# A change to a kernel

A Trainium2 kernel in Tile. Each change is traced through the code before it is run; then its result is given, and at the end why.

## The inputs

From the reference program:

~~~python
D_MODEL = 1024
BATCH = 1
SEQ = 2048
DEPTH = 1
N_MIXERS = 2
N_HEADS = 16
HEAD_DIM = D_MODEL // N_HEADS
KV_LATENT = D_MODEL // 4
IDX_HEADS = 8
IDX_DIM = 64
TOPK_MAX = 256
Q_BLOCK = 128
POOL_WINDOWS = (2, 4, 8, 16)
POOL_GROUPS = len(POOL_WINDOWS)
POOL_GROUP_DIM = D_MODEL // POOL_GROUPS
D_FF = -(-(8 * D_MODEL) // (3 * 256)) * 256
Q_COLS = N_HEADS * HEAD_DIM
QIDX_COLS = IDX_HEADS * IDX_DIM
A_IN_DIM = Q_COLS + KV_LATENT + QIDX_COLS + IDX_DIM + IDX_HEADS
N_A_LAYERS = (DEPTH + N_MIXERS - 1) // N_MIXERS
N_B_LAYERS = DEPTH // N_MIXERS
DEEPNORM_ALPHA = (2 * DEPTH) ** 0.25
DEEPNORM_BETA = (8 * DEPTH) ** -0.25
LN_EPS = 1e-5
RMS_EPS = 1e-6
kernel_name = 'hybrid_dsa_pool_deepnorm'
_drawn_inputs = setup_inputs
def setup_inputs(seed: int = 0) -> dict:
    key = jax.random.key(seed)
    ks = jax.random.split(key, 17)
    nrm = jax.random.normal
    f32 = jnp.float32
    d = D_MODEL
    return {
        'x': nrm(ks[0], (BATCH, SEQ, d), f32),
        'a_w_in': nrm(ks[1], (N_A_LAYERS, d, A_IN_DIM), f32) * d ** -0.5,
        'a_w_uk': nrm(ks[2], (N_A_LAYERS, N_HEADS, KV_LATENT, HEAD_DIM), f32) * KV_LATENT ** -0.5,
        'a_w_uv': nrm(ks[3], (N_A_LAYERS, N_HEADS, KV_LATENT, HEAD_DIM), f32) * KV_LATENT ** -0.5,
        'a_kv_norm_g': 1.0 + 0.02 * nrm(ks[4], (N_A_LAYERS, KV_LATENT), f32),
        'a_w_o': nrm(ks[5], (N_A_LAYERS, Q_COLS, d), f32) * (Q_COLS ** -0.5) * DEEPNORM_BETA,
        'b_w_in': nrm(ks[6], (N_B_LAYERS, d, d), f32) * d ** -0.5,
        'b_w_grp': nrm(ks[7], (N_B_LAYERS, POOL_GROUPS, POOL_GROUP_DIM, POOL_GROUP_DIM), f32) * POOL_GROUP_DIM ** -0.5,
        'b_scale': 1.0 + 0.1 * nrm(ks[8], (N_B_LAYERS, d), f32),
        'b_w_o': nrm(ks[9], (N_B_LAYERS, d, d), f32) * (d ** -0.5) * DEEPNORM_BETA,
        'f_w_gu': nrm(ks[10], (DEPTH, d, 2 * D_FF), f32) * d ** -0.5,
        'f_w_down': nrm(ks[11], (DEPTH, D_FF, d), f32) * (D_FF ** -0.5) * DEEPNORM_BETA,
        'ln_mix_g': 1.0 + 0.02 * nrm(ks[12], (DEPTH, d), f32),
        'ln_mix_b': 0.02 * nrm(ks[13], (DEPTH, d), f32),
        'ln_ffn_g': 1.0 + 0.02 * nrm(ks[14], (DEPTH, d), f32),
        'ln_ffn_b': 0.02 * nrm(ks[15], (DEPTH, d), f32),
    }
def setup_inputs(seed=0):
    import zlib
    import numpy as np
    out = dict(_drawn_inputs(seed))
    spreads = {}
    factors = {'a_kv_norm_g': 8.0,
     'ln_mix_g': 2.771,
     'ln_ffn_g': 8.252,
     'ln_ffn_b': 8.229,
     'ln_mix_b': 6.164}
    for name, (base, spread) in spreads.items():
        noise = np.random.default_rng([zlib.crc32(name.encode()), seed]).standard_normal(out[name].shape)
        drawn = base * np.exp(spread * noise) if base else spread * noise
        out[name] = jnp.asarray(drawn.astype(out[name].dtype))
    for name, factor in factors.items():
        out[name] = (out[name] * factor).astype(out[name].dtype)
    return out
~~~

## The kernel

This version passes the check below. Parts that the changes do not touch are left out, as marked.

~~~python
import itertools
import math
from contextlib import ExitStack
import numpy as np
import concourse.bass as bass
import concourse.tile as tile
from concourse import mybir
from concourse.masks import make_identity
F32 = mybir.dt.float32
F32R = mybir.dt.float32r
F16 = mybir.dt.float16
BF16 = mybir.dt.bfloat16
I32 = mybir.dt.int32
U16 = mybir.dt.uint16
AF = mybir.ActivationFunctionType
ALU = mybir.AluOpType
AX = mybir.AxisListType
PSUM = bass.MemoryType.PSUM
DRAM = bass.MemoryType.DRAM
P = 128
D = 1024
T = 2048
KT = D // P
H = 16
HD = 64
NPAIR = H // 2
C = 256
IH = 8
TOPK = 256
DFF = 2816
NFF = DFF // P
NB = T // P
QUART = 512
NQUART = T // QUART
BPQ = QUART // P
ALPHA = 2.0 ** 0.25
NEG = -1.0e30
OFF_Q, OFF_C, OFF_QI, OFF_KI, OFF_WI = 0, 1024, 1280, 1792, 1856
WCOLS = 1056
XB = 8
NHI, NLO = 2, 3
ORDER = "i0 w0 k0 h0 i1 k1 i2 k2 i3 k3 h3 h2 h1".split()
BITS = {0: [(2, 3)], 1: [(4, 5), (6, 7)], 2: [(8, 9), (10, 11)], 3: [(12, 13), (14, 15)]}
SIGNS = {0: [], 1: [], 2: [], 3: []}
def chunks(n):
    assert n <= 1024 and n != 640
    return [(0, n)] if n <= 512 else [(0, 512), (512, n - 512)]
def wide(n):
    if n == 640:
        c = 384
    elif n <= 1024:
        return [(0, n)]
    else:
        c = {1152: 768, 1280: 768, 1408: 896, 1536: 768, 1664: 768, 1792: 896}.get(n, 1024)
    return [(0, c), (c, n - c)]
def trunk(tc, x, w_in, w_uk, w_uv, kv_g, w_o, w_gu, w_down, lm_g, lm_b, lf_g, lf_b, out, stop=99):
    nc = tc.nc
    store = nc.scalar
    es = ExitStack()
    cst = es.enter_context(tc.tile_pool(name="cst", bufs=1))
    dram = es.enter_context(tc.tile_pool(name="dram", bufs=1, space=DRAM))
    class Banks:
        def __init__(self, name, **tags):
            self.tags = tags
            self.name = name
        def __enter__(self):
            self.cm = tc.tile_pool(name=self.name, bufs=1, space=PSUM, reuse_waits="tile")
            self.pool = self.cm.__enter__()
            return self
        def __exit__(self, *a):
            return self.cm.__exit__(*a)
        def __call__(self, tag):
            n, w = self.tags[tag]
            return self.pool.tile([P, 512 * w], F32, name=tag, tag=tag, bufs=n)
    ident = cst.tile([P, P], F32, name="ident")
    make_identity(nc, ident)
    phalf = cst.tile([P, 1], F32, name="phalf")
    nc.vector.memset(phalf, -0.5)
    one = cst.tile([P, 1], F32, name="one")
    nc.vector.memset(one, 1.0)
    qis = dram.tile([2, IH * HD, T], F32, name="qis")
    qs = dram.tile([NPAIR, 2, P, T], F32, name="qs")
    ks = dram.tile([NPAIR, 2, P, T], F32, name="ks")
    vs = dram.tile([T, D], F32, name="vs")
    os_ = dram.tile([NPAIR, P, T], F32, name="os_")
    hs = dram.tile([T, D], F32, name="hs")
    ht = [dram.tile([KT, P, QUART], F32, name=f"ht{q}") for q in range(NQUART)]
    gs = dram.tile([NFF, P, T], F32, name="gs")
    wkv = dram.tile([4, 2, P, D], F32, name="wkv")
    xs = dram.tile([NQUART, KT, 2, P, QUART], F32, name="xs")
    def f(ap):
        return ap.bitcast(F32)
    def split_lo(lo, src, hi, eng=None):
        (eng or nc.vector).tensor_tensor(out=lo, in0=src, in1=f(hi), op=ALU.subtract)
    def rsqrt_small(pool, var, eps, scale, tag):
        v, y, t, z = (pool.tile([P, 1], F32, name=tag + c, tag=tag + c, bufs=3) for c in "vytz")
        nc.vector.tensor_scalar(out=v, in0=var, scalar1=scale, scalar2=eps, op0=ALU.mult, op1=ALU.add)
        nc.gpsimd.tensor_tensor(out=y, in0=v, in1=phalf, op=ALU.pow)
        nc.vector.tensor_tensor(out=t, in0=y, in1=y, op=ALU.mult)
        nc.vector.tensor_tensor(out=t, in0=t, in1=v, op=ALU.mult)
        nc.vector.tensor_scalar(out=t, in0=t, scalar1=-0.5, scalar2=1.5, op0=ALU.mult, op1=ALU.add)
        nc.vector.tensor_tensor(out=z, in0=t, in1=y, op=ALU.mult)
        return z
    def wview(t, dims):
        n = int(np.prod(dims))
        pat = {2: "p (a b) -> p a b", 3: "p (a b c) -> p a b c"}[len(dims)]
        return t[:, :n].rearrange(pat, **dict(zip("abc", dims)))
    def load_split(pool, tag, dims, loads, nraw=2, nhi=NHI, nlo=NLO, cols=WCOLS):
        raw = pool.tile([P, cols], F32, name=tag + "raw", tag=tag + "raw", bufs=nraw)
        hi = pool.tile([P, cols], F32R, name=tag + "hi", tag=tag + "hi", bufs=nhi)
        lo = pool.tile([P, cols], F32R, name=tag + "lo", tag=tag + "lo", bufs=nlo)
        n = int(np.prod(dims))
        for fn, src in loads:
            nc.sync.dma_start(out=fn(wview(raw, dims)), in_=src)
        nc.gpsimd.tensor_scalar(out=hi[:, :n], in0=raw[:, :n], scalar1=1.0, scalar2=1.0, op0=ALU.mult, op1=ALU.mult)
        split_lo(lo[:, :n], raw[:, :n], hi[:, :n], nc.gpsimd)
        return wview(hi, dims), wview(lo, dims)
    def transposed(pool, bk, tag, src, t0, bufs, natbufs=2, nat=None, spill=None):
        his, los = [], []
        for kt in range(KT):
# ... lines 121 to 125 left out
            else:
                xt = pool.tile([P, BPQ, P], F32, name=tag + "n", tag=tag + "n", bufs=natbufs)
# ... lines 128 to 132 left out
            hi = pool.tile([P, QUART], F32R, name=tag + "h", tag=tag + "h", bufs=bufs)
            lo = pool.tile([P, QUART], F32R, name=tag + "l", tag=tag + "l", bufs=bufs)
# ... lines 135 to 142 left out
    def reloaded(pool, tag, src, bufs):
        his, los = [], []
        for kt in range(KT):
            hi = pool.tile([P, QUART], F32R, name=tag + "h", tag=tag + "h", bufs=bufs)
            lo = pool.tile([P, QUART], F32R, name=tag + "l", tag=tag + "l", bufs=bufs)
            nc.sync.dma_start(out=f(hi), in_=src[kt, 0])
            nc.sync.dma_start(out=f(lo), in_=src[kt, 1])
            his.append(hi)
            los.append(lo)
        return his, los
    def mm3(o, terms):
        n = len(terms)
        for i, (lh, ll, rh, rl) in enumerate(terms):
            nc.tensor.matmul(o, lhsT=lh, rhs=rh, start=(i == 0), stop=False)
            nc.tensor.matmul(o, lhsT=lh, rhs=rl, start=False, stop=False)
            nc.tensor.matmul(o, lhsT=ll, rhs=rh, start=False, stop=(i == n - 1))
    w3 = w_in.rearrange("(kt p) c -> p kt c", p=P)
    class at:
        def __init__(self, p):
            self.new = p
        def __enter__(self):
            self.p = tc.cur_priority
            tc.cur_priority = self.new
        def __exit__(self, *a):
            tc.cur_priority = self.p
    def later():
        return at(tc.cur_priority + 1000000)
    mark = {}
    def kv_weights():
        for i, w in enumerate((w_uk, w_uv)):
            u3 = w.rearrange("h (kt p) d -> p kt h d", p=P)
            for g in range(2):
                raw, hi, lo = S[7 + g][:, :D], S[9][:, :D].bitcast(F32R), S[10][:, :D].bitcast(F32R)
                for k in range(2):
                    nc.sync.dma_start(out=wview(raw, (2, 8, HD))[:, k], in_=u3[:, k, 8 * g:8 * g + 8, :])
                nc.scalar.copy(hi, raw)
                split_lo(lo, raw, hi)
                store.dma_start(out=wkv[2 * i + g, 0], in_=f(hi))
                store.dma_start(out=wkv[2 * i + g, 1], in_=f(lo))
    def kv_load(pp, i):
        hi = pp.tile([P, WCOLS], F32R, name="whi", tag="whi", bufs=NHI)
        lo = pp.tile([P, WCOLS], F32R, name="wlo", tag="wlo", bufs=NLO)
        nc.sync.dma_start(out=f(hi)[:, :D], in_=wkv[i, 0])
        nc.sync.dma_start(out=f(lo)[:, :D], in_=wkv[i, 1])
        return wview(hi, (2, 8, HD)), wview(lo, (2, 8, HD))
    def evac(pp, o, scale, dst, tok):
        raw = pp.tile([P, QUART], F32, name="evr", tag="evr", bufs=2)
        hi = pp.tile([P, QUART], F32R, name="evh", tag="evh", bufs=2)
        lo = pp.tile([P, QUART], F32R, name="evl", tag="evl", bufs=2)
        nc.scalar.activation(raw, o, AF.Copy, scale=scale)
        nc.scalar.copy(hi, raw)
        nc.gpsimd.tensor_tensor(out=lo, in0=raw, in1=f(hi), op=ALU.subtract)
        store.dma_start(out=dst[0, :, tok], in_=f(hi))
        store.dma_start(out=dst[1, :, tok], in_=f(lo))
    def proj_tile(pp, bk, xx, loads):
        xh, xl = xx
        wh, wl = load_split(pp, "w", (KT, P), loads)
        o = bk("mm")
        mm3(o, [(wh[:, k, :], wl[:, k, :], xh[k], xl[k]) for k in range(KT)])
        return o
    def index_part(pp, bk, st, t):
        t0 = t * QUART
# ... lines 205 to 211 left out
        kh = pp.tile([P, QUART], F32R, name="kh", tag="evh", bufs=2)
# ... lines 213 to 222 left out
        cth = pp.tile([P, 2, QUART], F32R, name="cth")
        ctl = pp.tile([P, 2, QUART], F32R, name="ctl")
        st["ct"] = cth, ctl
        for a in range(BPQ):
# ... lines 227 to 231 left out
            sq = pp.tile([P, C], F32, name="sq", tag="cn", bufs=2)
            ss = pp.tile([P, 1], F32, name="ss", tag="ss", bufs=4)
            nc.scalar.activation(sq, cb[:, :C], AF.Square, accum_out=ss)
            rs = rsqrt_small(pp, ss, 1e-6, 1.0 / C, "rms")
            cn = pp.tile([P, C], F32, name="cn", tag="cn", bufs=2)
# ... lines 237 to 244 left out
    def scores(pp, bk, st, b):
        q0 = b * P
        wi = st["wi"][b]
        for h in range(IH):
            if h % 4 == 0:
                qd = pp.tile([P, 2, 4, P], F32R, name="qd", tag="qd", bufs=2)
# ... lines 251 to 254 left out
            for (w0, wn) in wide((b + 1) * P):
# ... lines 256 to 259 left out
                rl = pp.tile([P, 1024], F32, name="rl", tag="rl", bufs=2)
# ... lines 261 to 267 left out
        nc.gpsimd.affine_select(out=dg, in_=dg, pattern=[[-1, P]], compare_op=ALU.is_ge, fill=NEG, base=0, channel_multiplier=1)
    def heads_part(pp, bk, st, t, xx):
        t0 = t * QUART
        tok = slice(t0, t0 + QUART)
        if xx is None:
            xx = reloaded(pp, "x", xs[t], XB)
        for j in range(NPAIR):
            o = proj_tile(pp, bk, xx, [(lambda v: v, w3[:, :, j * P:(j + 1) * P])])
            evac(pp, o, 0.125, qs[j], tok)
    def kv_part(pp, bk, st, t):
        t0 = t * QUART
# ... lines 279 to 287 left out
        for g in range(2):
            wh, wl = kv_load(pp, 2 + g)
            for a in range(BPQ):
# ... lines 291 to 293 left out
                ve = pp.tile([P, 512], F32, name="ve", tag="evl", bufs=2)
                nc.scalar.copy(ve, o)
                store.dma_start(out=vs[t0 + a * P:t0 + (a + 1) * P, g * 512:(g + 1) * 512], in_=ve)
    def small(tk, tag, dt=F32, m=1, bufs=2):
        return tk.tile([P, m], dt, name=tag, tag=tag, bufs=bufs)
    def col(t, i):
        return t[:, i:i + 1]
    def topk_bits(tk, grp):
        n = len(grp)
        u = []
        for b in grp:
            L = (b + 1) * P
            v = tk.tile([P, T], BF16, name="v16", tag="v16", bufs=4)
# ... lines 307 to 309 left out
        ft = tk.tile([P, T], F32, name="ft", tag="ft", bufs=1)
        def count(data, thr):
            for i, b in enumerate(grp):
                L = (b + 1) * P
                nc.vector.tensor_scalar(out=ft.bitcast(data[i].dtype)[:, :L], in0=data[i][:, :L], scalar1=col(thr, i), scalar2=None,
                                        op0=ALU.is_ge, op1=ALU.add, accum_out=col(cnt, i))
# ... lines 316 to 334 left out
        lo = []
        for i, b in enumerate(grp):
            L = (b + 1) * P
            nc.vector.tensor_scalar(out=ft[:, :L], in0=S[b], scalar1=col(basef, i), scalar2=col(topf, i), op0=ALU.max, op1=ALU.min)
            v = tk.tile([P, T], U16, name="u16", tag="v16", bufs=4)
# ... lines 340 to 351 left out
    def topk_signs(tk, b):
        L = (b + 1) * P
        ps_ = tk.tile([P, T], BF16, name="sj", tag="v16", bufs=4)
        sm, g = small(tk, "ssum", bufs=4), small(tk, "sg", I32, bufs=4)
        nf = small(tk, "nf", I32, bufs=4)
        def signs(bias):
            nc.scalar.activation(ps_[:, :L], S[b], AF.Sign, bias=bias, accum_out=sm)
# ... lines 359 to 367 left out
        ft = tk.tile([P, T], F32, name="ft", tag="ft", bufs=1)
        fb, sgn, lo, hi, lo2, thr = (small(tk, "t" + k, I32) for k in ("fb", "sgn", "lo", "hi", "lo2", "thr"))
# ... lines 370 to 385 left out
    def select(tk, b, thr, ft):
        L = (b + 1) * P
        nthr, sgn, neq, r = (small(tk, "s" + k) for k in ("nthr", "sgn", "neq", "r"))
        nc.vector.tensor_scalar(out=nthr, in0=thr, scalar1=-1.0, scalar2=None, op0=ALU.mult)
        s = tk.tile([P, T], BF16, name="s", tag="v16", bufs=4)
        u = tk.tile([P, T], BF16, name="u", tag="v16", bufs=4)
# ... lines 392 to 399 left out
    def attention(ap, bk, qlo, nk, nsm):
        part = max(w for b in range(qlo // P, nk // P) for _, w in wide((b + 1) * P))
        pcopy = nc.scalar.copy if nk < T else nc.any.tensor_copy
        for j in range(NPAIR):
            mark["pair"] = tc.cur_priority
            kk = []
            for e in range(2):
                kt_ = ap.tile([P, nk], F32R, name="kk", tag="kk", bufs=4)
# ... lines 408 to 410 left out
            vv = ap.tile([P, nk // P, P], F32, name="vv", tag="vv", bufs=2)
            nc.sync.dma_start(out=vv, in_=vs[0:nk, j * P:(j + 1) * P].rearrange("(a p) c -> p a c", p=P))
            for g in range((nk - qlo) // 256):
# ... lines 414 to 416 left out
                su = ap.tile([P, 2, 2, 2], F32, name="su", tag="su", bufs=2)
                rsum = ap.tile([P, 4], F32, name="rsum", tag="rsum", bufs=2)
                for e in range(2):
                    slope = float(np.float32(2.0 ** (-8.0 * (2 * j + e + 1) / H)))
                    qd = ap.tile([P, 2, 256], F32R, name="aqd", tag="aqd", bufs=4)
                    for r in range(2):
                        nc.sync.dma_start(out=f(qd)[r * HD:(r + 1) * HD], in_=qs[j, :, e * HD:(e + 1) * HD, q0:q0 + 256].rearrange("c d t -> d c t"))
                    for i in range(2):
                        b = b0 + i
                        L = (b + 1) * P
                        mx = ap.tile([P, 2], F32, name="mx", tag="mx", bufs=4)
                        nm = ap.tile([P, 1], F32, name="nm", tag="nm", bufs=4)
                        ws = wide(L)
                        pr[e, i] = []
                        for wi_, (w0, wn) in enumerate(ws):
                            bh = ap.tile([P, part], F32, name="bh", tag="bh", bufs=3)
                            nc.gpsimd.tensor_scalar(out=bh[:, :wn], in0=S[b][:, w0:w0 + wn], scalar1=slope, scalar2=1.0, op0=ALU.mult, op1=ALU.mult)
                            sm = ap.tile([P, part], F32, name="sm", tag="sm", bufs=nsm)
# ... lines 435 to 453 left out
                def prob(e, i, kb):
                    for (w0, wn, sm) in pr[e, i]:
                        if w0 <= kb * P < w0 + wn:
                            return sm[:, kb * P - w0:(kb + 1) * P - w0]
                ob = bk("oc")
                for kb2 in range(0, b0 + 2, 2):
                    for e in range(2):
                        tp = bk("tp")
                        last = kb2 == b0
                        for k in range(2):
                            for i in range(2):
                                if last and k == 1 and i == 0:
                                    continue
                                at = (k * 2 + i) * P
                                nc.tensor.transpose(tp[:, at:at + P], prob(e, i, kb2 + k), ident)
                        pt = ap.tile([P, 512], F32, name="pt", tag="pt", bufs=6)
                        if last:
                            pcopy(pt[:, 0:256], tp[:, 0:256])
                            pcopy(pt[:, 384:512], tp[:, 384:512])
                        else:
                            pcopy(pt, tp)
                        for k in range(2):
                            kb = kb2 + k
                            lo_ = P if (last and k == 1) else 0
                            nc.tensor.matmul(ob[e * HD:(e + 1) * HD, lo_:256], lhsT=vv[:, kb, e * HD:(e + 1) * HD],
                                             rhs=pt[:, k * 256 + lo_:(k + 1) * 256], start=(kb == 0), stop=(kb == b0 + 1))
                rb = bk("tp")
                for i in range(2):
                    rr = ap.tile([P, 2, HD], F32, name="rr", tag="rr", bufs=2)
                    nc.vector.tensor_copy(rr, rsum[:, 2 * i:2 * i + 2].rearrange("p (e o) -> p e o", o=1).broadcast_to([P, 2, HD]))
                    nc.tensor.transpose(rb[:, i * P:(i + 1) * P], rr.rearrange("p e d -> p (e d)"), ident)
                rt = ap.tile([P, 256], F32, name="rt", tag="rt", bufs=2)
                nc.scalar.copy(rt, rb[:, :256])
                of = ap.tile([P, 256], F32, name="of", tag="of", bufs=2)
                nc.vector.tensor_tensor(out=of, in0=ob[:, :256], in1=rt, op=ALU.mult)
                store.dma_start(out=os_[j, :, q0:q0 + 256], in_=of)
    def ln_consts(pool, g, b, tag):
        gt = pool.tile([P, D], F32, name=tag + "g")
        bt = pool.tile([P, D], F32, name=tag + "b")
        nc.sync.dma_start(out=gt, in_=g[0:1, :].broadcast_to([P, D]))
        nc.sync.dma_start(out=bt, in_=b[0:1, :].broadcast_to([P, D]))
        return gt, bt
    def layer_norm(pool, parts, gt, bt, tag):
        st = pool.tile([P, 2, 6], F32, name=tag + "st", tag=tag + "st", bufs=2)
        w = D // len(parts)
        for k in range(2):
            c = k * 512 % w
            nc.vector.bn_stats(st[:, k, :], parts[k * 512 // w][:, c:c + 512])
        mv = pool.tile([P, 2], F32, name=tag + "mv", tag=tag + "mv", bufs=2)
        nc.vector.bn_aggr(mv, st.rearrange("p a b -> p (a b)"))
        rs = rsqrt_small(pool, mv[:, 1:2], 1e-5, 1.0, tag)
        nmr = pool.tile([P, 1], F32, name=tag + "nm", tag=tag + "nm", bufs=2)
        nc.vector.scalar_tensor_tensor(nmr, mv[:, 0:1], -1.0, rs, op0=ALU.mult, op1=ALU.mult)
        for i, r in enumerate(parts):
            cs = slice(i * w, (i + 1) * w)
            nc.scalar.activation(r, r, AF.Identity, bias=nmr, scale=rs)
            nc.vector.tensor_tensor(out=r, in0=r, in1=gt[:, cs], op=ALU.mult)
            (nc.vector if i else nc.gpsimd).tensor_tensor(out=r, in0=r, in1=bt[:, cs], op=ALU.add)
    WOE = 3
    NOT = 4
    def out_proj(fe, wp, bk):
        w3 = w_o.rearrange("(kt p) c -> p kt c", p=P)
        wo = {}
        def weights(k):
            if k < WOE:
                hi, lo = ([fe.tile([P, 512], F32R, name=t, tag=t, bufs=NWP) for n in range(2)] for t in ("wh", "wl"))
                raw = [fe.tile([P, 512], F32, name="hx", tag=f"hx{n}0", bufs=4) for n in range(2)]
                for n in range(2):
                    nc.sync.dma_start(out=raw[n], in_=w3[:, k, n * 512:(n + 1) * 512])
            else:
                raw = wp.tile([P, D], F32, name="wor", tag="wor", bufs=2)
                hi = wp.tile([P, D], F32R, name=f"woh{k}")
                lo = wp.tile([P, D], F32R, name=f"wol{k}")
                nc.sync.dma_start(out=raw, in_=w3[:, k, :])
                raw, hi, lo = ([t[:, :512], t[:, 512:]] for t in (raw, hi, lo))
            for n in range(2):
                nc.scalar.copy(hi[n], raw[n])
                split_lo(lo[n], raw[n], hi[n])
                wo[k, n] = hi[n], lo[n]
        def load(b):
            rows = slice(b * P, (b + 1) * P)
            if b == 0:
                both = fe.tile([P, KT, 2 * P], F32, name="wr", tag="wr", bufs=1).bitcast(F32R)
                oh, ol = both[:, :, :P], both[:, :, P:]
            else:
                oh = wp.tile([P, NPAIR, P], F32R, name="oth", tag="oth", bufs=NOT)
                ol = wp.tile([P, NPAIR, P], F32R, name="otl", tag="otl", bufs=NOT)
            for k in range(2):
                raw = fe.tile([P, 4, P], F32, name="hx", tag=f"hx{k}1", bufs=2)
                ks_ = slice(4 * k, 4 * k + 4)
                nc.sync.dma_start(out=raw, in_=os_[ks_, :, rows].rearrange("j p t -> p j t"))
                nc.scalar.copy(oh[:, ks_], raw)
                split_lo(ol[:, ks_], raw, oh[:, ks_], nc.gpsimd)
            return oh, ol
        def norm(b, os2):
            rows = slice(b * P, (b + 1) * P)
            r = [fe.tile([P, 512], F32, name="r", tag="cc", bufs=NCC) for n in range(2)]
            for n in range(2):
                cs = slice(n * 512, (n + 1) * 512)
                nc.sync.dma_start(out=r[n], in_=x[rows, cs])
                nc.vector.scalar_tensor_tensor(r[n], r[n], ALPHA, os2[n], op0=ALU.mult, op1=ALU.add)
            layer_norm(fe, r, gt, bt, "l1")
            for n in range(2):
                store.dma_start(out=hs[rows, n * 512:(n + 1) * 512], in_=r[n])
            return r
        def turn(b, r):
            for n in range(2):
                rt = fe.tile([P, 4, P], F32, name="rt", tag=f"u{n + 2}", bufs=1)
                tp = bk("tp")
                for k in range(4):
                    nc.tensor.transpose(tp[:, k * P:(k + 1) * P], r[n][:, k * P:(k + 1) * P], ident)
                nc.scalar.copy(rt, tp.rearrange("p (k t) -> p k t", k=4))
                store.dma_start(out=ht[b // BPQ][4 * n:4 * n + 4, :, b % BPQ * P:(b % BPQ + 1) * P].rearrange("k p t -> p k t"), in_=rt)
        gt = None
# ... lines 568 to 596 left out
    def token_parts(fe, fp, half):
        parts = [[None] * 4 for _ in range(7)]
        def put(i, kt, src):
            pool = fe if i < 2 else fp
            hi = pool.tile([P, QUART], F32R, name=f"ch{i}", tag=f"ch{i}", bufs=4)
            lo = pool.tile([P, QUART], F32R, name=f"cl{i}", tag=f"cl{i}", bufs=4)
            nc.scalar.copy(hi, src)
            split_lo(lo, src, hi, nc.gpsimd if kt % 2 else nc.vector)
            parts[i][kt] = hi, lo
        def sub(o, a, b):
            nc.vector.tensor_tensor(out=o, in0=a, in1=b, op=ALU.subtract)
        xs_ = {}
        def load(k, n, kt):
            v = fe.tile([P, QUART], F32, name="hx", tag=f"hx{k}{n}", bufs=2 if n else 4)
            nc.sync.dma_start(out=v, in_=ht[2 * half + n][4 * k + kt])
            xs_[k, n, kt] = v
        for k in range(2):
            for kt in range(4):
                load(k, 0, kt)
                put(k, kt, xs_[k, 0, kt])
        yield parts
        for pair in ((0, 1), (2, 3)):
            for k in range(2):
                for kt in pair:
                    load(k, 1, kt)
            for kt in pair:
                sub(xs_[0, 0, kt], xs_[0, 1, kt], xs_[0, 0, kt])
                put(5, kt, xs_[0, 0, kt])
                sub(xs_[0, 0, kt], xs_[1, 1, kt], xs_[0, 0, kt])
                put(2, kt, xs_[0, 0, kt])
            for kt in pair:
                sub(xs_[0, 1, kt], xs_[1, 1, kt], xs_[0, 1, kt])
                put(3, kt, xs_[0, 1, kt])
                sub(xs_[1, 0, kt], xs_[0, 0, kt], xs_[1, 0, kt])
                put(4, kt, xs_[1, 0, kt])
                put(6, kt, xs_[1, 1, kt])
    def weight_parts(fe, rp, src):
        raw = rp.tile([P, KT, 2 * P], F32, name="wr", tag="wr", bufs=1)
        nc.sync.dma_start(out=raw, in_=src)
        a11, a12, a21, a22 = (raw[:, 4 * k:4 * k + 4, m * P:(m + 1) * P] for m in range(2) for k in range(2))
        s1, s2, s3 = (fe.tile([P, 4, P], F32, name=f"s{i}", tag=f"s{i}", bufs=1) for i in range(1, 4))
        s4 = s1
        def tt(o, a, b, op):
            nc.vector.tensor_tensor(out=o, in0=a, in1=b, op=op)
        out_ = []
        for i, v in enumerate((a11, a12, s2, s3, a22, s1, s4)):
            if i == 2:
                tt(s1, a21, a22, ALU.add)
                tt(s2, s1, a11, ALU.subtract)
            elif i == 3:
                tt(s3, a11, a21, ALU.subtract)
            elif i == 6:
                tt(s4, a12, s2, ALU.subtract)
            hi, lo = (fe.tile([P, 512], F32R, name=t, tag=t, bufs=NWP).rearrange("p (k c) -> p k c", k=4) for t in ("wh", "wl"))
            nc.scalar.copy(hi, v)
            split_lo(lo, v, hi, nc.gpsimd)
            out_.append((hi, lo))
        return out_
    def products(fe, fp, bk, wp_, hp, done, between):
        def prod(i):
            o = bk("mm")
            mm3(o, [(wp_[i][0][:, kt, :], wp_[i][1][:, kt, :], hp[i][kt][0], hp[i][kt][1]) for kt in range(4)])
            return o
        def tmp(tag, bufs):
            return fe.tile([P, QUART], F32, name=tag, tag=tag, bufs=bufs)
        def tt(o, a, b, op=ALU.add):
            nc.vector.tensor_tensor(out=o, in0=a, in1=b, op=op)
            return o
        u1 = tmp("u1", 1)
        nc.scalar.copy(u1, prod(0))
        done(0, 0, tt(tmp("cc", NCC), prod(1), u1))
        for _ in between:
            pass
        u2 = tt(tmp("u2", 1), prod(2), u1)
        u3 = tt(tmp("u3", 1), prod(3), u2)
        done(1, 0, tt(tmp("cc", NCC), u3, prod(4), ALU.subtract))
        p5 = prod(5)
        done(1, 1, tt(tmp("cc", NCC), p5, u3))
        u4 = tt(u2, p5, u2)
        done(0, 1, tt(tmp("cc", NCC), prod(6), u4))
    NWP = 7
    NCC = 6
    def gate_up(fe, fp, bk, before):
        g3 = w_gu.rearrange("(kt p) c -> p kt c", p=P)
        for half in range(2):
            t0 = half * (T // 2)
            more = token_parts(fe, fp, half)
            hp = next(more)
            if half == 0:
                more = itertools.chain(before, more)
            for q in range(NFF // 2):
                c0 = 2 * q * P
                sil = {}
                def gate(m, n, c):
                    nc.scalar.activation(c, c, AF.Silu)
                    sil[m, n] = c
                def up(m, n, c):
                    nc.vector.tensor_tensor(out=c, in0=c, in1=sil[m, n], op=ALU.mult)
                    store.dma_start(out=gs[2 * q + m, :, t0 + n * QUART:t0 + (n + 1) * QUART], in_=c)
                products(fe, fp, bk, weight_parts(fe, fe, g3[:, :, c0:c0 + 2 * P]), hp, gate, more)
                products(fe, fp, bk, weight_parts(fe, fp, g3[:, :, DFF + c0:DFF + c0 + 2 * P]), hp, up, more)
    NWDR = 3
    GROUPS = [[8, 8], [4, 4, 4, 2, 1, 1]]
    def down(dp, bk):
        gt, bt = ln_consts(dp, lf_g, lf_b, "lf")
        ya = [dp.tile([P, 512], F32, name=f"ya{b}") for b in range(NB)]
        for n in range(2):
            cs = slice(n * 512, (n + 1) * 512)
            wd = []
            b0 = 0
            for gi, nb in enumerate(GROUPS[n]):
                nt = nb * P
                jn = {8: 1, 4: 2, 2: 2, 1: 2}[nb]
                os__ = [bk("mm" if i < 6 else "tp") for i in range(nb)]
                for j0 in range(0, NFF, jn):
                    if gi == 0:
                        for j in range(j0, j0 + jn):
                            wh = dp.tile([P, 512], F32R, name="wdh", tag="wdh", bufs=24)
                            wl = dp.tile([P, 512], F32R, name="wdl", tag="wdl", bufs=24)
                            wr = dp.tile([P, 512], F32, name="wdr", tag="wdr", bufs=NWDR)
                            nc.sync.dma_start(out=wr, in_=w_down[j * P:(j + 1) * P, cs])
                            nc.gpsimd.tensor_scalar(out=wh, in0=wr, scalar1=1.0, scalar2=1.0, op0=ALU.mult, op1=ALU.mult)
                            split_lo(wl, wr, wh, nc.gpsimd)
                            wd.append((wh, wl))
                    gh = dp.tile([P, T // 2], F32R, name="gh", tag="gh", bufs=3)
                    gl = dp.tile([P, T // 2], F32R, name="gl", tag="gl", bufs=3)
                    gr = dp.tile([P, T // 2], F32, name="gr", tag="gr", bufs=2)
                    v = lambda t_: t_[:, :jn * nt].rearrange("p (j t) -> p j t", j=jn)
                    nc.sync.dma_start(out=v(gr), in_=gs[j0:j0 + jn, :, b0 * P:b0 * P + nt].rearrange("j p t -> p j t"))
                    nc.scalar.copy(gh[:, :jn * nt], gr[:, :jn * nt])
                    split_lo(gl[:, :jn * nt], gr[:, :jn * nt], gh[:, :jn * nt])
                    for jj in range(jn):
                        j = j0 + jj
                        wh, wl = wd[j]
                        for i, o in enumerate(os__):
                            at = slice(jj * nt + i * P, jj * nt + (i + 1) * P)
                            nc.tensor.matmul(o, lhsT=gh[:, at], rhs=wh, start=(j == 0), stop=False)
                            nc.tensor.matmul(o, lhsT=gh[:, at], rhs=wl, start=False, stop=False)
                            nc.tensor.matmul(o, lhsT=gl[:, at], rhs=wh, start=False, stop=(j == NFF - 1))
                for i, o in enumerate(os__):
                    b = b0 + i
                    rows = slice(b * P, (b + 1) * P)
                    r = ya[b] if n == 0 else dp.tile([P, 512], F32, name="yb", tag="yb", bufs=3)
                    nc.sync.dma_start(out=r, in_=hs[rows, cs])
                    nc.vector.scalar_tensor_tensor(r, r, ALPHA, o, op0=ALU.mult, op1=ALU.add)
                    if n == 1:
                        layer_norm(dp, [ya[b], r], gt, bt, "l2")
                        store.dma_start(out=out[rows, 0:512], in_=ya[b])
                        store.dma_start(out=out[rows, 512:D], in_=r)
                b0 += nb
    with tc.tile_pool(name="sbp", bufs=1, reuse_waits="tile") as sbp:
        S = {b: sbp.tile([P, (b + 1) * P], F32, name=f"S{b}") for b in range(8, 12)}
        kd = sbp.tile([P, T], F16, name="kd")
        S.update({b: sbp.tile([P, (b + 1) * P], F32, name=f"S{b}") for b in range(12, NB)})
        with later():
            kdi = S[NB - 5].bitcast(I32)
            for k in range(2):
                nc.gpsimd.iota(kdi[:, :T // 2], pattern=[[1, T // 2]], base=k * T // 2 - (T - P), channel_multiplier=-1)
                nc.vector.tensor_copy(kd[:, k * T // 2:(k + 1) * T // 2], kdi[:, :T // 2])
        with tc.tile_pool(name="tk", bufs=1, reuse_waits="tile") as tk:
            with tc.tile_pool(name="s0p", bufs=1, reuse_waits="tile") as s0p:
                S.update({b: s0p.tile([P, (b + 1) * P], F32, name=f"S{b}") for b in range(8)})
                with later():
                    for b in range(2):
                        o0 = T - P - b * P
                        L = (b + 1) * P
                        nc.vector.tensor_copy(S[b], kd[:, o0:o0 + L])
                        dg = S[b][:, b * P:L]
                        nc.gpsimd.affine_select(out=dg, in_=dg, pattern=[[-1, P]], compare_op=ALU.is_ge, fill=NEG, base=0, channel_multiplier=1)
                with tc.tile_pool(name="pp", bufs=1, reuse_waits="tile") as pp, Banks("psp", mm=(2, 1), sc=(2, 2), tp=(2, 1)) as bk:
                    st = {"gb": pp.tile([P, C], F32, name="gb"), "kst": pp.tile([P, T], F32R, name="kst"),
                          "wi": [pp.tile([P, IH], F32, name=f"wi{b}") for b in range(NB)]}
                    nc.sync.dma_start(out=st["gb"], in_=kv_g[0:1, :].broadcast_to([P, C]))
                    done = {}
                    for what, t in ((o[0], int(o[1])) for o in ORDER):
                        if what == "i":
                            done[t] = index_part(pp, bk, st, t)
                            for b in range(max(2, t * BPQ), (t + 1) * BPQ):
                                scores(pp, bk, st, b)
                            with later():
                                for grp in BITS[t]:
                                    topk_bits(tk, grp)
# ... lines 779 to 782 left out
                        elif what == "k":
                            kv_part(pp, bk, st, t)
                        else:
                            heads_part(pp, bk, st, t, done[t] if t in (0, 3) else None)
                if stop > 1:
                    with tc.tile_pool(name="ap0", bufs=1, reuse_waits="tile") as ap, Banks("psa", mm=(2, 2), tp=(3, 1), oc=(1, 1)) as bk:
                        attention(ap, bk, 0, 1024, 10)
            if stop > 2:
                with tc.tile_pool(name="ap1", bufs=1, reuse_waits="tile") as ap, Banks("psb", mm=(2, 2), tp=(3, 1), oc=(1, 1)) as bk:
                    attention(ap, bk, 1024, 1536, 12)
        if stop > 3:
            with tc.tile_pool(name="ap2", bufs=1, reuse_waits="tile") as ap, Banks("psc", mm=(2, 2), tp=(3, 1), oc=(1, 1)) as bk:
                attention(ap, bk, 1536, 2048, 14)
    if stop > 4:
        with Banks("psf", mm=(6, 1), tp=(2, 1)) as bk:
            with tc.tile_pool(name="fe", bufs=1, reuse_waits="tile") as fe:
                with tc.tile_pool(name="wp", bufs=1, reuse_waits="tile") as wp:
                    wo_ = out_proj(fe, wp, bk)
                    next(wo_)
                if stop > 5:
                    with tc.tile_pool(name="fp", bufs=1, reuse_waits="tile") as fp:
                        gate_up(fe, fp, bk, wo_)
            if stop > 6:
                with tc.tile_pool(name="dp", bufs=1, reuse_waits="tile") as dp:
                    down(dp, bk)
    es.close()
_INS = ['x', 'a_w_in', 'a_w_uk', 'a_w_uv', 'a_kv_norm_g', 'a_w_o', 'f_w_gu', 'f_w_down', 'ln_mix_g', 'ln_mix_b', 'ln_ffn_g', 'ln_ffn_b']
def program(stop=99):
    import concourse.bacc as bacc
    nc = bacc.Bacc("TRN2", target_bir_lowering=False, num_devices=1)
    shapes = dict(x=(T, D), a_w_in=(D, 1864), a_w_uk=(H, C, HD), a_w_uv=(H, C, HD), a_kv_norm_g=(1, C), a_w_o=(D, D),
                  f_w_gu=(D, 2 * DFF), f_w_down=(DFF, D), ln_mix_g=(1, D), ln_mix_b=(1, D), ln_ffn_g=(1, D), ln_ffn_b=(1, D))
    aps = [nc.dram_tensor("in_" + k, shapes[k], F32, kind="ExternalInput").ap() for k in _INS]
    out = nc.dram_tensor("out_0", (T, D), F32, kind="ExternalOutput").ap()
    with tile.TileContext(nc, schedule_with_timeline_sim=True) as tc:
        trunk(tc, *aps, out, stop=stop)
    return nc, shapes
def kernel(**inputs):
    from concourse.bass_utils import run_bass_kernel_spmd
    nc, shapes = program()
    arrays = {"in_" + k: np.ascontiguousarray(inputs[k]).reshape(shapes[k]) for k in _INS}
    r = run_bass_kernel_spmd(nc, [arrays], core_ids=[0])
    return r.results[0]["out_0"].reshape(1, T, D)
~~~

## The check

Each version is built for the chip and then run in the instruction-level simulator with its race detector on. The run must end, and the outputs must be finite and agree with the reference within bounds. A version can fail by a data race, a semaphore race, a deadlock, NaN or inf, wrong values, a read of memory that it has not written, or a refusal by the build. The simulator fills memory that was never written with NaN and refuses most reads of bytes that still belong to an earlier tile. Tile gives a tile its slot at its first write; tiles of one tag take their slots in the order in which the code first writes them, while other ready work may be reordered; a deadlock over slots is found when the kernel is built. The race detector takes semaphore waits and drains, with what follows from them, as order. Queue order serves between TensorE's matmuls and transposes, except in the row-tile case below; on another engine it does not order a compute instruction's write after an earlier compute instruction's read, whatever the distance. It also counts as data races, when nothing orders them, two engines on one PSUM bank and 32-partition quadrant, reads included; two matmuls from different row tiles of one tiling mode into one bank and quadrant; and two Pool instructions in which different Q7 cores both read or both write the same 16 partitions, the cores being counted from each operand's start partition. A wait on an engine's compute instruction covers its earlier compute instructions. Most reads of SBUF or PSUM bytes last written under another tensor's name are refused, padding included.

## Change 1, to the kernel above

~~~diff
--- before.py
+++ after.py
@@ -85,7 +85,7 @@
     os_ = dram.tile([NPAIR, P, T], F32, name="os_")
     hs = dram.tile([T, D], F32, name="hs")
     ht = [dram.tile([KT, P, QUART], F32, name=f"ht{q}") for q in range(NQUART)]
-    gs = dram.tile([NFF, P, T], F32, name="gs")
+    gs = [dram.tile([NFF // 2, P, T // 2], F32, name=f"gs{i}") for i in range(7)]
     wkv = dram.tile([4, 2, P, D], F32, name="wkv")
     xs = dram.tile([NQUART, KT, 2, P, QUART], F32, name="xs")
     def f(ap):
@@ -517,16 +517,13 @@
         def weights(k):
             if k < WOE:
                 hi, lo = ([fe.tile([P, 512], F32R, name=t, tag=t, bufs=NWP) for n in range(2)] for t in ("wh", "wl"))
-                raw = [fe.tile([P, 512], F32, name="hx", tag=f"hx{n}0", bufs=4) for n in range(2)]
-                for n in range(2):
-                    nc.sync.dma_start(out=raw[n], in_=w3[:, k, n * 512:(n + 1) * 512])
             else:
-                raw = wp.tile([P, D], F32, name="wor", tag="wor", bufs=2)
                 hi = wp.tile([P, D], F32R, name=f"woh{k}")
                 lo = wp.tile([P, D], F32R, name=f"wol{k}")
-                nc.sync.dma_start(out=raw, in_=w3[:, k, :])
-                raw, hi, lo = ([t[:, :512], t[:, 512:]] for t in (raw, hi, lo))
+                hi, lo = ([t[:, :512], t[:, 512:]] for t in (hi, lo))
+            raw = [fe.tile([P, 512], F32, name="hx", tag=f"hx{n}0", bufs=4) for n in range(2)]
             for n in range(2):
+                nc.sync.dma_start(out=raw[n], in_=w3[:, k, n * 512:(n + 1) * 512])
                 nc.scalar.copy(hi[n], raw[n])
                 split_lo(lo[n], raw[n], hi[n])
                 wo[k, n] = hi[n], lo[n]
@@ -675,75 +672,163 @@
         u4 = tt(u2, p5, u2)
         done(0, 1, tt(tmp("cc", NCC), prod(6), u4))
     NWP = 7
-    NCC = 6
+    NCC = 8
     def gate_up(fe, fp, bk, before):
         g3 = w_gu.rearrange("(kt p) c -> p kt c", p=P)
         for half in range(2):
-            t0 = half * (T // 2)
             more = token_parts(fe, fp, half)
             hp = next(more)
             if half == 0:
                 more = itertools.chain(before, more)
             for q in range(NFF // 2):
                 c0 = 2 * q * P
-                sil = {}
+                sil, g = {}, {}
                 def gate(m, n, c):
                     nc.scalar.activation(c, c, AF.Silu)
                     sil[m, n] = c
                 def up(m, n, c):
                     nc.vector.tensor_tensor(out=c, in0=c, in1=sil[m, n], op=ALU.mult)
-                    store.dma_start(out=gs[2 * q + m, :, t0 + n * QUART:t0 + (n + 1) * QUART], in_=c)
+                    g[m, n] = c
+                def keep(i, c):
+                    store.dma_start(out=gs[i][q, :, half * QUART:(half + 1) * QUART], in_=c)
                 products(fe, fp, bk, weight_parts(fe, fe, g3[:, :, c0:c0 + 2 * P]), hp, gate, more)
                 products(fe, fp, bk, weight_parts(fe, fp, g3[:, :, DFF + c0:DFF + c0 + 2 * P]), hp, up, more)
-    NWDR = 3
-    GROUPS = [[8, 8], [4, 4, 4, 2, 1, 1]]
-    def down(dp, bk):
+                s1, s2, s4 = (fe.tile([P, QUART], F32, name="cc", tag="cc", bufs=NCC) for _ in range(3))
+                for i, c in ((0, g[0, 0]), (1, g[1, 0]), (3, g[1, 1])):
+                    keep(i, c)
+                for i, o, a, b, op in ((4, s1, g[0, 1], g[1, 1], ALU.add), (6, g[0, 1], g[0, 0], g[0, 1], ALU.subtract),
+                                       (5, s2, s1, g[0, 0], ALU.subtract), (2, s4, g[1, 0], s2, ALU.subtract)):
+                    nc.gpsimd.tensor_tensor(out=o, in0=a, in1=b, op=op)
+                    keep(i, o)
+    LAST = [4, 2, 1, 1]
+    def down(fe, dp, bk):
+        NK = NFF // 2
+        NT = NB // 2
         gt, bt = ln_consts(dp, lf_g, lf_b, "lf")
-        ya = [dp.tile([P, 512], F32, name=f"ya{b}") for b in range(NB)]
-        for n in range(2):
-            cs = slice(n * 512, (n + 1) * 512)
-            wd = []
-            b0 = 0
-            for gi, nb in enumerate(GROUPS[n]):
-                nt = nb * P
-                jn = {8: 1, 4: 2, 2: 2, 1: 2}[nb]
-                os__ = [bk("mm" if i < 6 else "tp") for i in range(nb)]
-                for j0 in range(0, NFF, jn):
-                    if gi == 0:
-                        for j in range(j0, j0 + jn):
-                            wh = dp.tile([P, 512], F32R, name="wdh", tag="wdh", bufs=24)
-                            wl = dp.tile([P, 512], F32R, name="wdl", tag="wdl", bufs=24)
-                            wr = dp.tile([P, 512], F32, name="wdr", tag="wdr", bufs=NWDR)
-                            nc.sync.dma_start(out=wr, in_=w_down[j * P:(j + 1) * P, cs])
-                            nc.gpsimd.tensor_scalar(out=wh, in0=wr, scalar1=1.0, scalar2=1.0, op0=ALU.mult, op1=ALU.mult)
-                            split_lo(wl, wr, wh, nc.gpsimd)
-                            wd.append((wh, wl))
-                    gh = dp.tile([P, T // 2], F32R, name="gh", tag="gh", bufs=3)
-                    gl = dp.tile([P, T // 2], F32R, name="gl", tag="gl", bufs=3)
-                    gr = dp.tile([P, T // 2], F32, name="gr", tag="gr", bufs=2)
-                    v = lambda t_: t_[:, :jn * nt].rearrange("p (j t) -> p j t", j=jn)
-                    nc.sync.dma_start(out=v(gr), in_=gs[j0:j0 + jn, :, b0 * P:b0 * P + nt].rearrange("j p t -> p j t"))
-                    nc.scalar.copy(gh[:, :jn * nt], gr[:, :jn * nt])
-                    split_lo(gl[:, :jn * nt], gr[:, :jn * nt], gh[:, :jn * nt])
-                    for jj in range(jn):
-                        j = j0 + jj
-                        wh, wl = wd[j]
-                        for i, o in enumerate(os__):
-                            at = slice(jj * nt + i * P, jj * nt + (i + 1) * P)
-                            nc.tensor.matmul(o, lhsT=gh[:, at], rhs=wh, start=(j == 0), stop=False)
-                            nc.tensor.matmul(o, lhsT=gh[:, at], rhs=wl, start=False, stop=False)
-                            nc.tensor.matmul(o, lhsT=gl[:, at], rhs=wh, start=False, stop=(j == NFF - 1))
-                for i, o in enumerate(os__):
-                    b = b0 + i
-                    rows = slice(b * P, (b + 1) * P)
-                    r = ya[b] if n == 0 else dp.tile([P, 512], F32, name="yb", tag="yb", bufs=3)
-                    nc.sync.dma_start(out=r, in_=hs[rows, cs])
-                    nc.vector.scalar_tensor_tensor(r, r, ALPHA, o, op0=ALU.mult, op1=ALU.add)
-                    if n == 1:
-                        layer_norm(dp, [ya[b], r], gt, bt, "l2")
-                        store.dma_start(out=out[rows, 0:512], in_=ya[b])
-                        store.dma_start(out=out[rows, 512:D], in_=r)
-                b0 += nb
+        tag_u3 = ["s1", "s2", "s3", "u1", "u2", "u3"]
+        t1, b22 = {}, {}
+        def tile_(tag, bufs, dt=F32):
+            return fe.tile([P, 512], dt, name=tag, tag=tag, bufs=bufs)
+        def tt(o, a, b, op, eng=nc.vector):
+            eng.tensor_tensor(out=o, in0=a, in1=b, op=op)
+            return o
+        def quadrant(o, k, m, n):
+            nc.sync.dma_start(out=o, in_=w_down[(2 * k + m) * P:(2 * k + m + 1) * P, n * 512:(n + 1) * 512])
+            return o
+        def weights(i, k):
+            if i == 0:
+                return quadrant(tile_("hx01", 2), k, 0, 0)
+            if i == 1:
+                return quadrant(tile_("hx11", 2), k, 1, 0)
+            if i == 5:
+                b11, b12 = quadrant(tile_("hx01", 2), k, 0, 0), quadrant(tile_("hx11", 2), k, 0, 1)
+                b22[k] = quadrant(dp.tile([P, 512], F32, name=f"b22{k}"), k, 1, 1)
+                t1[k] = tt(dp.tile([P, 512], F32, name=f"t1{k}", tag=f"t1{k}"), b12, b11, ALU.subtract)
+                return tt(b12, b22[k], t1[k], ALU.subtract)
+            if i == 6:
+                b12 = quadrant(tile_("hx01", 2), k, 0, 1)
+                return tt(b12, b22[k], b12, ALU.subtract)
+            if i == 4:
+                return t1[k]
+            if i == 3:
+                b21, t2 = quadrant(tile_("hx01", 2), k, 1, 0), tt(tile_("hx11", 2), b22[k], t1[k], ALU.subtract)
+                return tt(t2, t2, b21, ALU.subtract)
+            return b22[k]
+        def split_weights(i, k):
+            w = weights(i, k)
+            if i == 2:
+                hi = dp.tile([P, 512], F32R, name=f"t1{k}", tag=f"t1{k}")
+                lo = tile_("wl", NWP, F32R) if k < NWP else tile_("wh", NWP, F32R)
+            else:
+                hi, lo = tile_("wh", NWP, F32R), tile_("wl", NWP, F32R)
+            nc.scalar.copy(hi, w)
+            split_lo(lo, w, hi, nc.gpsimd)
+            return hi, lo
+        def tokens(s, load):
+            raw = tile_(f"hx{s}0", 4)
+            hi, lo = tile_(f"ch{s}", 4, F32R), tile_(f"cl{s}", 4, F32R)
+            load(raw)
+            nc.scalar.copy(hi, raw)
+            split_lo(lo, raw, hi)
+            return hi, lo
+        def mm(o, g, w, start, stop):
+            nc.tensor.matmul(o, lhsT=g[0], rhs=w[0], start=start, stop=False)
+            nc.tensor.matmul(o, lhsT=g[0], rhs=w[1], start=False, stop=False)
+            nc.tensor.matmul(o, lhsT=g[1], rhs=w[0], start=False, stop=stop)
+        def banks(n):
+            return [bk("mm" if i < 6 else "tp") for i in range(n)]
+        def product(i):
+            os2 = banks(NT)
+            for k in range(NK):
+                w = split_weights(i, k)
+                for s in range(2):
+                    hi, lo = tokens(s, lambda raw: nc.sync.dma_start(out=raw, in_=gs[i][k, :, s * 512:(s + 1) * 512]))
+                    for c in range(4):
+                        cs = slice(c * P, (c + 1) * P)
+                        mm(os2[4 * s + c], (hi[:, cs], lo[:, cs]), w, k == 0, k == NK - 1)
+            return os2
+        def rows(half, i):
+            b = i + (i // BPQ + half) * BPQ
+            return slice(b * P, (b + 1) * P)
+        def residual(o, half, i, n):
+            r = dp.tile([P, 512], F32, name="hr", tag="hr", bufs=2)
+            nc.sync.dma_start(out=r, in_=hs[rows(half, i), n * 512:(n + 1) * 512])
+            nc.vector.scalar_tensor_tensor(o, r, ALPHA, o, op0=ALU.mult, op1=ALU.add)
+        def finish(half, i, y0, y1):
+            layer_norm(dp, [y0, y1], gt, bt, "l2")
+            for n, y in enumerate((y0, y1)):
+                store.dma_start(out=out[rows(half, i), n * 512:(n + 1) * 512], in_=y)
+        p = product(0)
+        u = [dp.tile([P, 512], F32, name=f"du{i}") for i in range(NT)]
+        for i in range(NT):
+            nc.scalar.copy(u[i], p[i])
+        p = product(1)
+        c11 = [tt(tile_("cc", NCC), p[i], u[i], ALU.add) for i in range(NT)]
+        for i in range(NT):
+            residual(c11[i], 0, i, 0)
+        p = product(5)
+        for i in range(NT):
+            tt(u[i], p[i], u[i], ALU.add)
+        p = product(6)
+        c21 = [tt(tile_(tag_u3[i], 1) if i < 6 else dp.tile([P, 512], F32, name=f"dv{i}"), p[i], u[i], ALU.add) for i in range(NT)]
+        p = product(4)
+        c22 = fe.tile([P, KT, 2 * P], F32, name="wr", tag="wr", bufs=1).rearrange("p (i k) c -> p i (k c)", i=4)
+        c22 = [c22[:, i] for i in range(4)] + [dp.tile([P, 512], F32, name=f"dw{i}") for i in range(4)]
+        for i in range(NT):
+            nc.scalar.copy(c22[i], p[i])
+            tt(u[i], p[i], u[i], ALU.add)
+        for i in range(NT):
+            tt(c22[i], c22[i], c21[i], ALU.add, nc.gpsimd)
+            residual(c22[i], 1, i, 1)
+            residual(c21[i], 1, i, 0)
+            residual(u[i], 0, i, 1)
+        p = product(3)
+        for i in range(NT):
+            tt(c21[i], c21[i], p[i], ALU.subtract)
+        for i in range(NT):
+            finish(1, i, c21[i], c22[i])
+        w = []
+        i0 = 0
+        for nb in LAST:
+            p = banks(nb)
+            jn = 4 // nb
+            for k0 in range(0, NK, jn):
+                if nb == LAST[0]:
+                    w.append(split_weights(2, k0))
+                kn = min(jn, NK - k0)
+                def load(raw):
+                    nc.sync.dma_start(out=raw[:, :kn * nb * P].rearrange("p (k t) -> p k t", k=kn),
+                                      in_=gs[2][k0:k0 + kn, :, i0 * P:(i0 + nb) * P].rearrange("k p t -> p k t"))
+                hi, lo = tokens(k0 // jn % 2, load)
+                for k in range(k0, k0 + kn):
+                    for c in range(nb):
+                        cs = slice(((k - k0) * nb + c) * P, ((k - k0) * nb + c + 1) * P)
+                        mm(p[c], (hi[:, cs], lo[:, cs]), w[k], k == 0, k == NK - 1)
+            for c in range(nb):
+                i = i0 + c
+                tt(u[i], p[c], u[i], ALU.add)
+                finish(0, i, c11[i], u[i])
+            i0 += nb
     with tc.tile_pool(name="sbp", bufs=1, reuse_waits="tile") as sbp:
         S = {b: sbp.tile([P, (b + 1) * P], F32, name=f"S{b}") for b in range(8, 12)}
         kd = sbp.tile([P, T], F16, name="kd")
@@ -802,9 +887,9 @@
                 if stop > 5:
                     with tc.tile_pool(name="fp", bufs=1, reuse_waits="tile") as fp:
                         gate_up(fe, fp, bk, wo_)
-            if stop > 6:
-                with tc.tile_pool(name="dp", bufs=1, reuse_waits="tile") as dp:
-                    down(dp, bk)
+                if stop > 6:
+                    with tc.tile_pool(name="dp", bufs=1, reuse_waits="tile") as dp:
+                        down(fe, dp, bk)
     es.close()
 _INS = ['x', 'a_w_in', 'a_w_uk', 'a_w_uv', 'a_kv_norm_g', 'a_w_o', 'f_w_gu', 'f_w_down', 'ln_mix_g', 'ln_mix_b', 'ln_ffn_g', 'ln_ffn_b']
 def program(stop=99):
~~~

### Trace

1. The diff, in order.
- `gs`: one DRAM tile [22,128,2048] becomes seven, `gs0`..`gs6`, each [11,128,1024].
- `weights(k)` in `out_proj`: tag `wor` goes; raws come from `fe` tags `hx00` and `hx10`, 4 slots each.
- `NCC` 6 to 8: tag `cc` in `fe`.
- `gate_up`: `g[m, n]` is kept; three more `cc` tiles, four Pool operations, seven stores per q.
- `down`: rewritten as seven products over K = 11 with 8 banks each. It uses `fe` tags `wh wl hx* ch* cl* cc s* u* wr` and `dp` names `b22k t1k du dv dw hr`. `LAST` replaces `GROUPS`.
- The `dp` pool now opens while `fe` is live.

2. `gs`. For q=0, half=0, `keep(0, g[0,0])` writes columns 0:512; half=1 writes 512:1024. q reaches 10, so all 11 rows are filled. `product(i)` reads `gs[i][k, :, s*512:(s+1)*512]` with k 0..10 and s 0..1. Each row is written under its own name before that read, and Tile tracks the tiles.

3. Algebra. m is the K part and n the token part: A11=g00, A12=g10, A21=g01, A22=g11. Stored: 4 = A21+A22, 5 = that−A11, 6 = A11−A21, 2 = A12−S2. `s1` reads `g[0,1]` before its in-place overwrite, and Tile orders that pair. Weights: T1=B12−B11, T2=B22−T1, T3=B22−B12, T4=T2−B21. Combined: C11=P1+P2; `u`=P1+P6; `c21`=u+P7; `c22`=P5+c21; `u`+=P5; `c21`−=P4; `u`+=P3. That is the Winograd scheme, and it matches. `rows(1, 4)` gives b = 4+(1+1)*4 = 12, which is the second quarter of the second half. `rows(0, 4)` gives 8. The residuals go once to each of the four quadrants.

4. `cc` slots. The gate pass holds 4 tiles and the up pass 4, making 8. Does `s1` wait for ever? `up` reads every `sil`, freeing those four slots before `s1` is first written. The three new tiles have stores as their last readers. In `down`, `c11` takes all 8 and nothing later uses `cc`. This closes.

5. Other slots. `split_weights` for i=2 puts `hi` in `t1{k}`; the old `t1[k]` is last read in `product(3)`, which comes earlier. Its `lo` tiles number 7 in `wl` and 4 in `wh`, each within 7, and no later allocation takes those tags. `hx01` and `hx11` have two slots, and each temporary ends with its split. `s1..s3`, `u1..u3` and `wr` are each written once in `down`, after gate and up are over. No cycle is found.

6. PSUM. `banks(8)` takes 6 `mm` and 2 `tp`, all eight banks. After `product(0)` the copies into `u[i]` read each bank, so `product(1)` can take them. After `product(4)` the copy and the add both read `p[i]` before the next product. In `LAST` only `mm` is used, at most 4 at once. Each output is one bank with `start` at k=0 alone. The Pool operations in `gate_up`, and `tt(c22[i], c22[i], c21[i], ALU.add, nc.gpsimd)`, have only SBUF operands, which is legal.

7. `weights(k)` raws. K = 0..7 takes a `hx00` and a `hx10` each, released by copy and split. Four slots suffice. Where the left-out `out_proj` lines place their calls is not visible, but each use ends within the function.

8. `LAST`, last trips. nb=4: jn=1, kn=1, and 512 columns are loaded. nb=2: jn=2; at k0=10, `kn = min(2, 1)` = 1, so `load(raw)` writes 1*2*128 = 256 columns. Then `nc.scalar.copy(hi, raw)` reads all 512, and `split_lo(lo, raw, hi)` does so too. Is the rest written? `raw = tile_(f"hx{s}0", 4)` is a new tile, so columns 256:512 still belong to an earlier tile. nb=1: at k0=8, kn=3, 384 columns are written and 512 read. The matmuls ignore the tail, but the copy reads it. If the kernel builds, this read is refused on every schedule.

9. Space with `fe` and `fp` open, per partition in bytes. All these tiles are 2048 except `wr` (8*256*4 = 8192).
- `wh`, `wl`: 14 tiles, 28672.
- `hx00`, `hx10` at 4 and `hx01`, `hx11` at 2: 12 tiles, 24576.
- `ch0 cl0 ch1 cl1` at 4: 16 tiles, 32768.
- `s1..s3`: 6144; `u1..u3`: 6144.
- `cc`, 8: 16384.
- `wr`: 8192.
`fe` is 122880 before its small tiles.
`fp`: `ch2..ch6` and `cl2..cl6` at 4 are 40 tiles, 81920, plus its own `wr` 8192: 90112.
Sum: 212992, which is 208 KiB exactly. `ident` adds 512, and `phalf` and `one` add more. The `l1` small tiles in `fe` (stats, mv, twelve [P,1] temporaries, nm) add about 640 more. The total is near 214200.

10. The limit. The Trainium skill's SBUF page gives 224 KiB active less 16 KiB descriptor scratch, about 208 KiB = 212992. The new total is over by about 1.2 KiB. The earlier code had `cc` at 6, 4096 less, near 210100, which fits. Could any of these tags be idle? `put` uses four kts for every i 0..6; `weight_parts` uses `wr` from both pools and all of `wh`/`wl`; `load` uses all four `hx` tags. None is idle, and both pools are live in `gate_up(fe, fp, bk, wo_)`.

11. The other pools. `wp` loses `wor` (8192) while `fe` gains 4096, so that stage shrinks. `dp`: constants 8192, `b22` and `t1` 45056, `du` 16384, `hr` 4096, `dv` 4096, `dw` 8192 = 86016. With `fe` that makes 208896 plus small tiles, near 210900, which fits. Only the `fe`+`fp` stage passes the limit, and the removal of `wor` does not help it, as `wor` lay in `wp`.

12. Weighing. Two faults stand: the allocation of `fe` with `fp`, met at build, and the partial load in `LAST`, met in simulation near the end. The first comes earlier if the usable limit is the 208 KiB stated; its margin is small and the page says "about". The second is certain once the kernel runs. The forecast is a refusal by the build for lack of SBUF space, with the stale read in `tokens` as the runner-up.

Verdict before the run: the build refuses it (chance of passing: 3 in 100).

### Result

The version was refused by the build.

~~~text
ValueError: Not enough space for pool "fp" with 88 kb per partition, max_allocated=0 in MemoryType.SB. There was 86.65625 kb per partition left
  Pool allocated at kernel.py:888
  line 907, in kernel: nc, shapes = program()
  line 903, in program: trunk(tc, *aps, out, stop=stop)
  line 893, in trunk: es.close()
~~~

## Trying a fix

Steps 9 and 10 found this: `fp` asks 88 KiB, 90112 bytes, and 86.65625 KiB is left beside `fe`, so 1376 bytes are missing. One `cc` slot, 2048 bytes, covers it. The partial read of step 8 is mended too.

~~~diff
--- before.py
+++ after.py
@@ -673,5 +673,5 @@
         done(0, 1, tt(tmp("cc", NCC), prod(6), u4))
     NWP = 7
-    NCC = 8
+    NCC = 7
     def gate_up(fe, fp, bk, before):
         g3 = w_gu.rearrange("(kt p) c -> p kt c", p=P)
@@ -745,10 +745,10 @@
             split_lo(lo, w, hi, nc.gpsimd)
             return hi, lo
-        def tokens(s, load):
+        def tokens(s, load, n=512):
             raw = tile_(f"hx{s}0", 4)
             hi, lo = tile_(f"ch{s}", 4, F32R), tile_(f"cl{s}", 4, F32R)
             load(raw)
-            nc.scalar.copy(hi, raw)
-            split_lo(lo, raw, hi)
+            nc.scalar.copy(hi[:, :n], raw[:, :n])
+            split_lo(lo[:, :n], raw[:, :n], hi[:, :n])
             return hi, lo
         def mm(o, g, w, start, stop):
@@ -784,5 +784,5 @@
             nc.scalar.copy(u[i], p[i])
         p = product(1)
-        c11 = [tt(tile_("cc", NCC), p[i], u[i], ALU.add) for i in range(NT)]
+        c11 = [tt(tile_("cc", NCC) if i < NCC else dp.tile([P, 512], F32, name=f"dc{i}"), p[i], u[i], ALU.add) for i in range(NT)]
         for i in range(NT):
             residual(c11[i], 0, i, 0)
@@ -820,5 +820,5 @@
                     nc.sync.dma_start(out=raw[:, :kn * nb * P].rearrange("p (k t) -> p k t", k=kn),
                                       in_=gs[2][k0:k0 + kn, :, i0 * P:(i0 + nb) * P].rearrange("k p t -> p k t"))
-                hi, lo = tokens(k0 // jn % 2, load)
+                hi, lo = tokens(k0 // jn % 2, load, kn * nb * P)
                 for k in range(k0, k0 + kn):
                     for c in range(nb):
~~~

With seven `cc` slots 88.65625 KiB is left for `fp`, 672 bytes to spare. Four `g` tiles plus `s1`, `s2`, `s4` fill seven once `up` has freed the `sil` tiles. `dc7` brings `dp` to 88064 bytes and about 640 of small tiles, against 90784 left. The short trips now read only loaded columns. A fault in left-out lines or in the accuracy of the seven products remains the main risk. Chance of passing: 82 in 100.

The patched version passed the check.

The run confirms the space account and that seven `cc` slots do not deadlock; the patched version was not run on a chip. The patch cures the fault by asking for less memory. It gives up one of the change's two added slots. The bounded copy and split in `tokens` ran only together with it, so neither hunk is proven alone.

## Why change 1 failed

The deciding rule is the build's: a pool must fit, per partition, in what the pools still open leave. The Trainium skill's SBUF page, with about 208 KiB usable, agrees. Before the change six `cc` slots left room for `fp`. The removed `wor` lay in `wp`, which closes before `fp` opens, so it gives nothing back there.

On a chip. The build refuses this version, so no program exists and nothing reaches a chip.

The trace in hindsight. Steps 9 and 10 decided it. Step 10, "over by about 1.2 KiB": the message gives 1376 bytes, 1.34 KiB. Step 1, "seven products over K = 11 with 8 banks each": only six take 8 banks; the seventh, with `split_weights(2, k0)`, runs through `LAST` with 4, 2, 1 and 1. Step 4, "The three new tiles have stores as their last readers": in the code's order this is true only of `s4`; Pool subtractions read `s1` and `s2` after their `keep` calls. Step 5, "are each written once in `down`": `c21[i]` is also rewritten by `residual`, the subtraction of `p[i]` and `layer_norm`. Step 5, "each temporary ends with its split": `b11` and `b21` end in a subtraction.

Step 7 partly rested on left-out `out_proj` lines. The result settles the doubt about the usable limit. Step 8's unwritten tail in `tokens` follows from the printed lines, but no run showed its refusal: the failing version was never simulated, and the patched version no longer reads the tail.

To carry over. When a change makes a pool larger, by more slots or by more or wider tiles, and that pool stays open under others, add up in bytes every pool open at each stage, and credit removed tiles only to stages where their own pool is live.
